# A change to a kernel

A Trainium2 kernel in Tile. Each change is traced through the code before it is run; then its result is given, and at the end why.

## The inputs

From the reference program:

~~~python
D_MODEL = 1024
BATCH = 1
SEQ = 512
DEPTH = 2
CHUNK = 64
N_A_LAYERS = DEPTH // 2
N_B_LAYERS = DEPTH - N_A_LAYERS
EPS = 1e-6
MA_HEADS = 8
MA_QK = 64
MA_V = D_MODEL // MA_HEADS
MA_CONV = 4
MA_QK_COLS = 2 * MA_HEADS * MA_QK
MA_PROJ = MA_QK_COLS + 2 * D_MODEL + 2 * MA_HEADS
SB_HEADS = 16
SB_DIM = D_MODEL // SB_HEADS
SB_BLOCK = 128
PEER_HEADS = 8
PEER_NKEYS = 128
PEER_EXPERTS = PEER_NKEYS * PEER_NKEYS
PEER_QDIM = 256
PEER_TOPK = 16
PEER_BLOCK = 128
kernel_name = 'hybrid_mlstm_stickbreaking_peer'
_drawn_inputs = setup_inputs
def setup_inputs(seed: int = 0) -> dict:
    key = jax.random.key(seed)
    ks = jax.random.split(key, 24)
    f32 = jnp.float32
    d = D_MODEL
    def nrm(k, shape, scale):
        return jax.random.normal(k, shape, f32) * scale
    def gain(k, shape):
        return 1.0 + 0.02 * jax.random.normal(k, shape, f32)
    if_base = jnp.concatenate([jnp.zeros((MA_HEADS,), f32), jnp.linspace(3.0, 6.0, MA_HEADS, dtype=f32)])
    return {
        'x': nrm(ks[0], (BATCH, SEQ, d), 1.0),
        'c': nrm(ks[1], (BATCH, d), 1.0),
        'ada_w': nrm(ks[2], (DEPTH, d, 6 * d), 0.5 * d ** -0.5),
        'ada_b': nrm(ks[3], (DEPTH, 6 * d), 0.01),
        'norm_mix_g': gain(ks[4], (DEPTH, d)),
        'norm_ffn_g': gain(ks[5], (DEPTH, d)),
        'ma_w_in': nrm(ks[6], (N_A_LAYERS, d, MA_PROJ), d ** -0.5),
        'ma_conv_w': nrm(ks[7], (N_A_LAYERS, MA_CONV, MA_QK_COLS), MA_CONV ** -0.5),
        'ma_b_if': if_base + nrm(ks[8], (N_A_LAYERS, 2 * MA_HEADS), 0.1),
        'ma_hnorm_g': gain(ks[9], (N_A_LAYERS, MA_HEADS, MA_V)),
        'ma_w_out': nrm(ks[10], (N_A_LAYERS, d, d), d ** -0.5),
        'kv_ada_w': nrm(ks[11], (d, 2 * d), 0.5 * d ** -0.5),
        'kv_ada_b': nrm(ks[12], (2 * d,), 0.01),
        'kv_norm_g': gain(ks[13], (d,)),
        'kv_w': nrm(ks[14], (d, 2 * d), d ** -0.5),
        'k_norm_g': gain(ks[15], (SB_DIM,)),
        'sb_w_q': nrm(ks[16], (N_B_LAYERS, d, d), d ** -0.5),
        'sb_q_norm_g': gain(ks[17], (N_B_LAYERS, SB_DIM)),
        'sb_w_out': nrm(ks[18], (N_B_LAYERS, d, d), d ** -0.5),
        'peer_w_q': nrm(ks[19], (DEPTH, d, PEER_HEADS * PEER_QDIM), d ** -0.5),
        'peer_sub_keys': nrm(ks[20], (DEPTH, 2, PEER_NKEYS, PEER_QDIM // 2), (PEER_QDIM // 2) ** -0.5),
        'peer_u': nrm(ks[21], (DEPTH, PEER_EXPERTS, d), d ** -0.5),
        'peer_v': nrm(ks[22], (DEPTH, PEER_EXPERTS, d), PEER_HEADS ** -0.5),
    }
def setup_inputs(seed=0):
    import zlib
    import numpy as np
    out = dict(_drawn_inputs(seed))
    spreads = {}
    factors = {'ada_b': 3.67,
     'norm_mix_g': 7.136,
     'norm_ffn_g': 4.581,
     'ma_hnorm_g': 8.0,
     'kv_ada_b': 8.0,
     'kv_norm_g': 8.0,
     'k_norm_g': 8.0,
     'sb_q_norm_g': 8.0}
    for name, (base, spread) in spreads.items():
        noise = np.random.default_rng([zlib.crc32(name.encode()), seed]).standard_normal(out[name].shape)
        drawn = base * np.exp(spread * noise) if base else spread * noise
        out[name] = __import__('jax').numpy.asarray(drawn.astype(out[name].dtype))
    for name, factor in factors.items():
        out[name] = (out[name] * factor).astype(out[name].dtype)
    return out
~~~

## The kernel

This version passes the check below. Parts that the changes do not touch are left out, as marked.

~~~python
from contextlib import ExitStack
import concourse.bass as bass
import concourse.tile as tile
from concourse import mybir
from concourse.masks import make_identity
F32 = mybir.dt.float32
F32R = mybir.dt.float32r
F16 = mybir.dt.float16
I32 = mybir.dt.int32
U32 = mybir.dt.uint32
AF = mybir.ActivationFunctionType
OP = mybir.AluOpType
AX = mybir.AxisListType
PSUM = bass.MemoryType.PSUM
DRAM = bass.MemoryType.DRAM
D = 1024
T = 512
KD = D // 128
EPS = 1e-6
NA = 128
LAYERS = 2
NGT = 1
ND = T - 128 * NGT
T0 = T - ND
NSUB = ND // 32
KPRE = 56
UROUTE = 230
UCHUNK = 22
RCHUNK = 2.2
KSB = 12
GSTEP = (6, 5, 4, 3, 2)
HLB = 4
CHUNK = 8
ROWS8 = ((0, 0), (0, 8), (1, 0), (2, 0))
NB4 = 13
NCAND = 8 * len(ROWS8) + 4 * NB4
GSCALE = 16384.0
MAGIC = 12582912.0
NEG = -3.0e38
TAP = None
def body(tc, nc, A, ctx):
    V, S, G, PE = nc.vector, nc.scalar, nc.gpsimd, nc.tensor
    const = ctx.enter_context(tc.tile_pool(name="const", bufs=1))
    xp = ctx.enter_context(tc.tile_pool(name="xp", bufs=1))
    wp = ctx.enter_context(tc.tile_pool(name="wp", bufs=3))
    dram = ctx.enter_context(tc.tile_pool(name="dram", bufs=1, space=DRAM))
    psA = ctx.enter_context(tc.tile_pool(name="psA", bufs=2, space=PSUM))
    def pp():
        return psA.tile([128, 512], F32, name="pp")
    cc = const.tile([128, KD], F32, name="cc")
    nc.sync.dma_start(cc, A["c"])
    csil = const.tile([128, KD], F32, name="csil")
    S.activation(csil, cc, AF.Silu)
    adab = const.tile([128, 14, KD], F32, name="adab")
    nc.sync.dma_start(adab[:, 0:12], A["ada_b"])
    nc.sync.dma_start(adab[:, 12:14], A["kv_ada_b"])
    mod = const.tile([128, 14, KD], F32, name="mod")
    gn = const.tile([128, 5, KD], F32, name="gn")
    nc.sync.dma_start(gn, A["gains"])
    geff = const.tile([128, 5, KD], F32, name="geff")
    ones = const.tile([128, 128], F32, name="ones")
    V.memset(ones, 1.0)
    eps = const.tile([128, 1], F32, name="eps")
    V.memset(eps, EPS)
    rt = const.tile([128, 4], F32, name="rt")
    scrap = const.tile([128, 1], F32, name="scrap")
    ident = const.tile([128, 128], F32, name="ident")
    make_identity(nc, ident)
    x = [xp.tile([128, T], F32, name=f"x{k}") for k in range(KD)]
    def hpair(pool):
        return [[pool.tile([128, T], F32R, name=f"h{a}{k}", bufs=1) for k in range(KD)] for a in "hl"]
    background = []
    def tick(n):
        for _ in range(min(n, len(background))):
            background.pop(0)()
    def split(hi, lo, src, eng):
        S.copy(hi, src)
        eng.tensor_tensor(lo, src, hi.bitcast(F32), op=OP.subtract)
    def wload(ap, eng):
        raw = wp.tile([128, 1024], F32, name="wraw")
        nc.sync.dma_start(raw, ap)
        hi = wp.tile([128, 1024], F32R, name="whi", bufs=HLB)
        lo = wp.tile([128, 1024], F32R, name="wlo", bufs=HLB)
        split(hi, lo, raw, eng)
        return hi, lo
    def proj(ps, w, h, t0=0):
        (hi, lo), (hh, hl) = w, h
        n = 0
        for k in range(KD):
            ws = slice(k * 128, (k + 1) * 128)
            for a, b in ((hi, hh), (hi, hl), (lo, hh)):
                PE.matmul(ps, a[:, ws], b[k][:, t0:T], start=n == 0, stop=n == 3 * KD - 1)
                n += 1
    def proj_v(ap, vt, pool, h, ticks=0):
        hh, hl = h
        for half in range(2):
            pv = [pool.tile([128, 512], F32, name=f"pv{t}", bufs=1) for t in range(4)]
            for kk in range(4):
                hi, lo = wload(ap[half, kk], G)
                tick(ticks)
                for k2 in range(2):
                    k = 2 * kk + k2
                    ws = slice(k2 * 512, (k2 + 1) * 512)
                    for t in range(4):
                        ts = slice(t * 128, (t + 1) * 128)
                        for i, (a, b) in enumerate(((hh, hi), (hh, lo), (hl, hi))):
                            PE.matmul(pv[t], a[k][:, ts], b[:, ws], start=k == 0 and i == 0, stop=k == KD - 1 and i == 2)
            for t in range(4):
                S.copy(vt[t][:, half * 512:(half + 1) * 512], pv[t])
    def ada(j, ap, pool, ring=None, flush=False):
        def start():
            acc[j] = pool.tile([128, 1024], F32, name="acc", bufs=2)
        def part(k):
            raw = ring[k % len(ring)] if ring else pool.tile([128, 1024], F32, name="araw", bufs=2)
            nc.sync.dma_start(raw, ap[k])
            if k == 0:
                V.tensor_scalar(acc[j], raw, csil[:, 0:1], None, op0=OP.mult)
            else:
                V.scalar_tensor_tensor(acc[j], raw, csil[:, k:k + 1], acc[j], op0=OP.mult, op1=OP.add)
        def end():
            ps = pp()
            for k in range(KD):
                PE.matmul(ps[:, k:k + 1], acc[j][:, k * 128:(k + 1) * 128], ones[:, 0:1], start=True, stop=True)
            V.tensor_tensor(mod[:, j], ps[:, 0:KD], adab[:, j], op=OP.add)
            if j in scale_of:
                gain(scale_of[j], j)
        def step(k):
            def run():
                if k == 0:
                    start()
                part(k)
                if k == KD - 1:
                    ends.append(end)
                if ends and (k == 3 or k == KD - 1 and flush):
                    ends.pop(0)()
            return run
        return [step(k) for k in range(KD)]
    acc, sums, ends = {}, {}, []
    scale_of = {1: 0, 4: 1, 7: 2, 10: 3, 13: 4}
    def gain(i, j):
        V.scalar_tensor_tensor(geff[:, i], mod[:, j], 1.0, gn[:, i], op0=OP.add, op1=OP.mult)
    def square(ss, k, pool, eng=None):
        if k == 0 and eng:
            sums[0] = pool.tile([128, T], F32, name="sqs", bufs=1)
            S.activation(sums[0], x[k], AF.Square)
            return
        sq = pool.tile([128, T], F32, name="sq", bufs=2)
        S.activation(sq, x[k], AF.Square)
        if eng and k < KD - 2:
            eng.tensor_tensor(sums[0], sums[0], sq, op=OP.add)
            return
        for a in ([sums[0]] if eng and k == KD - 2 else []) + [sq]:
            for t in range(4):
                PE.matmul(ss[:, t:t + 1], a[:, t * 128:(t + 1) * 128], ones[:, 0:1],
                          start=t == 0 and a is (sums[0] if eng else sq) and k == (KD - 2 if eng else 0),
                          stop=k == KD - 1 and t == 3)
    def sqrt_ahead():
        S.activation(scrap, eps, AF.Sqrt)
    def rstd(ss, pin=False):
        S.activation(rt, ss[:, 0:4], AF.Sqrt, bias=eps, scale=1.0 / D)
        r = V.reciprocal(rt, rt)
        if pin:
            tc.keep_in_program_order(r)
    def across(pool):
        pr = pp()
        for t in range(4):
            PE.matmul(pr[:, t * 128:(t + 1) * 128], rt[:, t:t + 1].to_broadcast([128, 128]), ident, start=True, stop=True)
        rr = pool.tile([128, T], F32, name="rr", bufs=1)
        V.tensor_copy(rr, pr)
        return rr
    def in_order():
        return tc.manual_schedule(engines={nc.vector.engine, nc.scalar.engine, nc.gpsimd.engine})
    def scaled(i, k, xa):
        S.activation(xa[k], x[k], AF.Copy, scale=geff[:, i, k:k + 1])
    def modulate(h, rr, i, xa, j, pool):
        for k in range(KD):
            u = pool.tile([128, T], F32, name="u", bufs=3)
            if k % 2:
                G.tensor_tensor(u, xa[k], rr, op=OP.mult)
            else:
                V.scalar_tensor_tensor(u, x[k], geff[:, i, k:k + 1], rr, op0=OP.mult, op1=OP.mult)
            sh = mod[:, j, k:k + 1]
            S.activation(h[0][k], u, AF.Identity, bias=sh)
            V.scalar_tensor_tensor(h[1][k], u, sh, h[0][k].bitcast(F32), op0=OP.add, op1=OP.subtract)
    def ada_of(l, j, pool, ring=None, flush=False):
        return ada(l * 6 + j, A["ada_w"][l, j], pool, ring, flush)
    def residual(e, ps, j):
        V.scalar_tensor_tensor(x[e], ps, mod[:, j, e:e + 1], x[e], op0=OP.mult, op1=OP.add)
    def out_proj(ap, j, h, pool, ticks=0):
        with tc.tile_pool(name="ss", bufs=1, space=PSUM) as sp:
            ss = sp.tile([128, 512], F32, name="ss")
            for e in range(KD):
                w = wload(ap[e], G)
                tick(ticks)
                ps = pp()
                proj(ps, w, h)
                residual(e, ps, j)
                square(ss, e, pool, G)
                if e == KD - 3:
                    sqrt_ahead()
            rstd(ss)
    def mlstm():
        with ExitStack() as st:
            keep = st.enter_context(tc.tile_pool(name="ml", bufs=1))
            s1 = st.enter_context(ExitStack())
            hin = s1.enter_context(tc.tile_pool(name="mlh", bufs=1))
            qk = [keep.tile([128, T], F32, name=f"qk{e}") for e in range(8)]
            vt = [keep.tile([128, D], F32, name=f"vt{t}") for t in range(4)]
            hx = hpair(hin)
            ahead = []
            with tc.tile_pool(name="nrm", bufs=1) as nrm:
                ss = pp()
                for k in range(KD):
                    square(ss, k, nrm)
                ms = ExitStack()
                ms.enter_context(tc.manual_schedule(engines={nc.tensor.engine, nc.vector.engine, nc.sync.engine}))
                for f in ada_of(0, 1, keep, vt):
                    f()
                rstd(ss)
                rr = across(nrm)
                for k in range(KD):
                    G.tensor_tensor(qk[k], x[k], rr, op=OP.mult)
                steps = ada_of(0, 0, keep, vt, True)
                for f in steps[:4]:
                    f()
                for k in range(KD):
                    S.activation(qk[k], qk[k], AF.Copy, scale=geff[:, 0, k:k + 1])
                for f in steps[4:]:
                    f()
                ahead += [wload(A["w_gate"], G), wload(A["w_qk"][0], G), wload(A["w_qk"][1], G)]
                for k in range(KD):
                    sh = mod[:, 0, k:k + 1]
                    S.activation(hx[0][k], qk[k], AF.Identity, bias=sh)
                    V.scalar_tensor_tensor(hx[1][k], qk[k], sh, hx[0][k].bitcast(F32), op0=OP.add, op1=OP.subtract)
                ms.close()
            for j in range(2, 6):
                background.extend(ada_of(0, j, keep))
            for j in range(2):
                background.extend(ada_of(1, j, keep))
            for j in range(2):
                background.extend(ada(12 + j, A["kv_ada_w"][j], keep, flush=j == 1))
            oc = keep.tile([128, 80], F32, name="oc")
            V.memset(oc, 0.0)
            V.memset(oc[:, 40:41], 1.0)
            cw = keep.tile([128, 8, 4], F32, name="cw")
            nc.sync.dma_start(cw, A["conv"])
            hg = keep.tile([128, 8], F32, name="hg")
            nc.sync.dma_start(hg, A["hnorm"])
            bif = keep.tile([8, 2], F32, name="bif")
            nc.sync.dma_start(bif, A["b_if"])
            sel = keep.tile([8, 8, 128], F32, name="sel")
# ... lines 252 to 254 left out
            row = early.enter_context(tc.tile_pool(name="mlrow", bufs=1))
            wk = early.enter_context(tc.tile_pool(name="mlc", bufs=2))
            if True:
                w = ahead.pop(0)
                ps = pp()
                proj(ps, w, hx)
                gi = row.tile([8, T], F32, name="gi")
                gf = row.tile([8, T], F32, name="gf")
# ... lines 263 to 266 left out
                lf = row.tile([8, T], F32, name="lf")
                S.activation(lf, gf, AF.Abs)
                S.activation(lf, lf, AF.Exp, scale=-1.0)
                S.activation(lf, lf, AF.Ln, bias=ones[0:8, 0:1])
                V.scalar_tensor_tensor(lf, gf, 0.0, lf, op0=OP.min, op1=OP.subtract)
                mt = row.tile([8, T], F32, name="mt")
                V.tensor_tensor_scan(mt, lf, gi, 0.0, OP.add, OP.max)
                bb = row.tile([8, T], F32, name="bb")
# ... lines 275 to 277 left out
                em = lf
                S.activation(em, mt, AF.Exp, scale=-1.0)
                rw = keep.tile([8, T], F32, name="rw")
                V.tensor_tensor(rw, bb, mt, op=OP.subtract)
                pairs = [(I, J) for I in range(4) for J in range(I, 4)]
                cb = row.tile([8, 10, 128], F32, name="cb")
                for n, (I, J) in enumerate(pairs):
                    if I == J:
                        s = slice(I * 128, (I + 1) * 128)
                        V.tensor_tensor(cb[:, n], gi[:, s], bb[:, s], op=OP.subtract)
                    else:
                        V.tensor_scalar(cb[:, n], cb[:, n - 1], bb[:, J * 128 - 1:J * 128], None, op0=OP.add)
            for e in range(8):
                w = ahead.pop(0) if ahead else wload(A["w_qk"][e], G)
                tick(2 if e > 1 else 0)
                ps = pp()
                proj(ps, w, hx)
                buf = wk.tile([128, T + 3], F32, name="cbuf")
                V.memset(buf[:, 0:3], 0.0)
                S.copy(buf[:, 3:T + 3], ps)
                cv = wk.tile([128, T], F32, name="cv")
# ... lines 299 to 306 left out
                PE.transpose(pc[:, 80 + J * 8:88 + J * 8], em[:, J * 128:(J + 1) * 128], ident[0:8, 0:8])
            cols = keep.tile([128, 14, 8], F32, name="cols")
            V.tensor_copy(cols.rearrange("p a b -> p (a b)"), pc[:, 0:112])
            early.close()
            wk = s1.enter_context(tc.tile_pool(name="mlw", bufs=2))
            with tc.tile_pool(name="mlpv", bufs=1, space=PSUM) as pvp:
                proj_v(A["w_v"], vt, pvp, hx, 3)
            og = [wk.tile([128, T], F32, name=f"og{e}", bufs=1) for e in range(8)]
            num = [keep.tile([128, T], F32, name=f"num{e}") for e in range(8)]
            def gate_steps():
                for e in range(8):
                    hi, lo = wload(A["w_o"][e], G)
                    ps = pp()
                    n = 0
                    for k in range(KD):
                        ws = slice(k * 128, (k + 1) * 128)
                        for a, b in ((hi, hx[0]), (hi, hx[1]), (lo, hx[0])):
                            PE.matmul(ps, a[:, ws], b[k], start=n == 0, stop=n == 3 * KD - 1)
                            n += 1
                            if n == 3 * KD:
                                S.copy(og[e], ps)
                            yield
            gates = gate_steps()
            def gate(n):
                for _ in range(n):
                    next(gates, None)
            with tc.tile_pool(name="mlps", bufs=1, space=PSUM) as pq:
                dn = pq.tile([40, T], F32, name="dn")
                def total(c, src):
                    PE.matmul(dn, oc[:, 40 - c:80 - c], src, start=c == 0, stop=c == 39)
                def rows_of(h):
                    rb = pq.tile([128, T], F32, name="rb", bufs=2)
                    PE.matmul(rb, sel[:, h], rw, start=True, stop=True)
                    return rb
                def scores_of(h, I):
                    e, r0 = h // 2, 64 * (h % 2)
                    rows = slice(r0, r0 + 64)
                    sp = pq.tile([128, T], F32, name="sp", bufs=2)
                    PE.matmul(sp[:, I * 128:T], qk[4 + e][rows, I * 128:I * 128 + 128], qk[e][rows, I * 128:T],
                              start=True, stop=True)
                    return sp
                def weights_of(h, I, rb, sp):
                    lo, s = I * 128, slice(I * 128, T)
                    Dm = wk.tile([128, T], F32, name="Dm")
                    for J in range(I, 4):
                        js = slice(J * 128, (J + 1) * 128)
                        n = pairs.index((I, J))
                        if I == J:
                            V.tensor_scalar(Dm[:, js], rb[:, js], cols[:, n, h:h + 1], 0.0, op0=OP.add, op1=OP.min)
                            S.activation(Dm[:, js], Dm[:, js], AF.Exp)
                        else:
                            S.activation(Dm[:, js], rb[:, js], AF.Exp, bias=cols[:, n, h:h + 1])
                    G.affine_select(Dm[:, lo:lo + 128], Dm[:, lo:lo + 128], pattern=[[1, 128]], compare_op=OP.is_ge,
                                    fill=0.0, base=0, channel_multiplier=-1)
                    Pm = wk.tile([128, T], F32, name=f"P{min(I, 1)}")
                    V.scalar_tensor_tensor(Pm[:, s], sp[:, s], 0.125, Dm[:, s], op0=OP.mult, op1=OP.mult)
                    return Pm
                ms = ExitStack()
                ms.enter_context(tc.manual_schedule(engines={nc.tensor.engine}))
                rb = rows_of(0)
                late = None
                for h in range(8):
                    tick(4)
                    pn = pq.tile([128, T], F32, name="pn")
                    sps = [scores_of(h, 0), scores_of(h, 1)]
                    P0 = None
                    for I in range(4):
                        Pm = weights_of(h, I, rb, sps[I])
                        gate(GSTEP[I])
                        if I == 0 and late:
                            total(32 + h - 1, late)
                        s = slice(I * 128, T)
                        PE.matmul(pn[:, s], vt[I][:, h * 128:(h + 1) * 128], Pm[:, s], start=I == 0, stop=I == 3)
                        if I < 2:
                            sps.append(scores_of(h, I + 2))
                        if I == 0:
                            P0 = Pm
                        else:
                            G.tensor_tensor(P0[:, s], P0[:, s], Pm[:, s], op=OP.add)
                    if h < 7:
# ... lines 387 to 390 left out
                    late = wk.tile([128, T], F32, name="cv")
# ... lines 392 to 396 left out
                rows2 = keep.tile([8, 2, T], F32, name="rows2")
# ... lines 398 to 403 left out
                dm = keep.tile([128, 4, 8], F32, name="dm")
# ... lines 405 to 415 left out
            keep2 = st.enter_context(tc.tile_pool(name="ml2", bufs=1))
            wk = st.enter_context(tc.tile_pool(name="mlw2", bufs=2))
            hout = hpair(keep2)
            with tc.tile_pool(name="mlps2", bufs=2, space=PSUM) as pq:
                for h in range(8):
                    rb = pq.tile([128, T], F32, name="rb")
# ... lines 422 to 424 left out
                    y = wk.tile([128, T], F32, name="cv")
                    V.tensor_tensor(y, num[h], rb, op=OP.mult)
                    split(hout[0][h], hout[1][h], y, (V, G)[h % 2])
            tick(len(background))
            out_proj(A["w_out"], 2, hout, wk)
    def stick():
        with ExitStack() as st:
            keep = st.enter_context(tc.tile_pool(name="sb", bufs=1))
            s1 = st.enter_context(ExitStack())
            hin = s1.enter_context(tc.tile_pool(name="sbh", bufs=1))
            wk = s1.enter_context(tc.tile_pool(name="sbw", bufs=2))
            hx = hpair(hin)
            hq = hpair(s1.enter_context(tc.tile_pool(name="sbq", bufs=1)))
            nrm = s1.enter_context(tc.tile_pool(name="sbn", bufs=1))
            kT = [keep.tile([128, T], F32, name=f"kT{e}") for e in range(8)]
            qT = [keep.tile([128, T], F32, name=f"qT{e}") for e in range(8)]
            for j in (2, 4, 3, 5):
                background.extend(ada_of(1, j, wk, flush=j == 5))
            with in_order():
                for k in range(1, KD, 2):
                    scaled(4, k, kT)
                rr = across(nrm)
                modulate(hx, rr, 4, kT, 12, nrm)
            g2 = keep.tile([128, 2], F32, name="g2")
            nc.sync.dma_start(g2, A["qk_gain"])
            V.tensor_scalar(g2[:, 1:2], g2[:, 1:2], 0.125, None, op0=OP.mult)
            oc = keep.tile([128, 2], F32, name="oc2")
# ... lines 452 to 454 left out
            vt = [keep.tile([128, D], F32, name=f"sv{t}") for t in range(4)]
            nq = keep.tile([128, 4, 16], F32, name="nq")
            rq = keep.tile([128, 4, 16], F32, name="rq")
            with tc.tile_pool(name="sbps", bufs=1, space=PSUM) as pq:
                ssk = pq.tile([128, 4, 16], F32, name="ssk")
                for e in range(8):
                    w = wload(A["w_k"][e], G)
                    tick(2 if e else 0)
                    ps = pp()
                    proj(ps, w, hx)
                    S.copy(kT[e], ps)
                    sq = wk.tile([128, T], F32, name="sq2")
                    S.activation(sq, kT[e], AF.Square)
                    for J in range(4):
                        PE.matmul(ssk[:, J, 2 * e:2 * e + 2], sq[:, J * 128:(J + 1) * 128], oc, start=True, stop=True)
                proj_v(A["kv_v"], vt, pq, hx, 1)
                for k in range(1, KD, 2):
                    scaled(2, k, qT)
                modulate(hq, rr, 2, qT, 6, nrm)
                rk = keep.tile([128, 4, 16], F32, name="rk")
                S.activation(rk, ssk, AF.Sqrt, bias=eps, scale=1.0 / 64.0)
                V.reciprocal(rk, rk)
                for e in range(8):
                    ps = pp()
                    rx = wk.tile([128, 4, 2, 64], F32, name="rx")
# ... lines 480 to 484 left out
                ssq = pq.tile([128, 4, 16], F32, name="ssq")
                for e in range(8):
                    w = wload(A["w_q"][e], G)
                    tick(2)
                    ps = pp()
                    proj(ps, w, hq)
                    S.activation(qT[e], ps, AF.Identity, scale=g2[:, 1:2])
                    sq = wk.tile([128, T], F32, name="sq2")
                    S.activation(sq, ps, AF.Square)
                    for J in range(4):
                        PE.matmul(ssq[:, J, 2 * e:2 * e + 2], sq[:, J * 128:(J + 1) * 128], oc,
                                  start=True, stop=True)
                S.activation(nq, ssq, AF.Sqrt, bias=eps, scale=1.0 / 64.0)
                V.reciprocal(rq, nq)
                V.tensor_scalar(nq, rq, -1.0, None, op0=OP.mult)
            tick(len(background))
            s1.close()
            wk = st.enter_context(tc.tile_pool(name="sbw2", bufs=2))
            oh, ol = hpair(wk)
            with tc.tile_pool(name="sbps2", bufs=1, space=PSUM) as pq:
                def scores(h):
# ... lines 506 to 508 left out
                    for J in range(4):
                        n = (J + 1) * 128
                        js = slice(J * 128, n)
                        z = pq.tile([128, T], F32, name="z", bufs=3)
                        PE.matmul(z[:, :n], qT[e][rows, js], kT[e][rows, :n], start=True, stop=True)
                        p = wk.tile([128, T], F32, name=f"p{J}")
                        m = wk.tile([128, T], F32, name="m", bufs=3)
                        S.activation(p[:, :n], z[:, :n], AF.Sigmoid, scale=rq[:, J, h:h + 1])
                        S.activation(m[:, :n], z[:, :n], AF.Sigmoid, scale=nq[:, J, h:h + 1])
                        G.affine_select(m[:, js], m[:, js], pattern=[[-1, 128]], compare_op=OP.is_gt, fill=1.0,
                                        base=0, channel_multiplier=1)
                        G.affine_select(p[:, js], p[:, js], pattern=[[-1, 128]], compare_op=OP.is_gt, fill=0.0,
                                        base=0, channel_multiplier=1)
                        ex = wk.tile([128, T + 1], F32, name="ex", bufs=3)
# ... lines 523 to 528 left out
                def mix(h, ps):
                    e, r0 = h // 2, 64 * (h % 2)
                    rows = slice(r0, r0 + 64)
                    aT = wk.tile([128, 4, T], F32, name="aT")
                    for J in range(4):
                        tp = pq.tile([128, 4, 128], F32, name="tp", bufs=2)
# ... lines 535 to 537 left out
                    po = pq.tile([128, T], F32, name="po")
                    for I in range(4):
                        s = slice(I * 128, T)
                        PE.matmul(po[:, s], vt[I][:, e * 128:(e + 1) * 128], aT[:, I, s], start=I == 0, stop=I == 3)
                    S.copy(oh[e][rows], po[rows])
                    V.tensor_tensor(ol[e][rows], po[rows], oh[e][rows].bitcast(F32), op=OP.subtract)
# ... lines 544 to 549 left out
    iota = const.tile([128, 128], F16, name="iota")
    G.iota(iota, pattern=[[1, 128]], base=0, channel_multiplier=0, allow_small_or_imprecise_dtypes=True)
    def bc(a, *dims):
        return a.to_broadcast([128, *dims])
    def top16(m, ix, s):
        V.max(m[:, 0:8], s)
        V.max_index(ix[:, 0:8], m[:, 0:8], s)
        V.match_replace(s, m[:, 0:8], s, NEG)
        V.max(m[:, 8:16], s)
        V.max_index(ix[:, 8:16], m[:, 8:16], s)
    def route(t, tv, ti, sc, gdst, out):
        cd = sc.tile([128, 8, NCAND], F32, name="cd")
# ... lines 562 to 568 left out
        gt = sc.tile([128, 8, 16], F32, name="gt")
        px = sc.tile([128, 8, 16], U32, name="px")
# ... lines 571 to 573 left out
        eg = sc.tile([128, 8, 16], F32, name="eg")
# ... lines 575 to 578 left out
        def small(name, dt=F32):
            return sc.tile([128, 128], dt, name=name)
        def floor(dst, src, step):
            V.tensor_scalar(dst, src, 1.0 / step, -0.5 + 0.5 / step, op0=OP.mult, op1=OP.add)
            V.tensor_scalar(dst, dst, MAGIC, None, op0=OP.add)
            V.tensor_scalar(dst, dst, MAGIC, None, op0=OP.subtract)
# ... lines 585 to 593 left out
        V.tensor_scalar(up, pf, 32.0, None, op0=OP.is_ge)
        yield 0.2
        V.tensor_scalar(d, f8, 1.0, 0.0, op0=OP.subtract, op1=OP.max)
# ... lines 597 to 599 left out
        V.tensor_tensor(e, e, up, op=OP.mult)
        yield 0.2
        V.tensor_tensor(ii, d, e, op=OP.add)
        yield 0.2
        V.tensor_scalar(e, f8, 1.0, 8.0, op0=OP.is_equal, op1=OP.mult)
# ... lines 605 to 607 left out
        V.tensor_tensor(d, d, e, op=OP.add)
# ... lines 609 to 611 left out
        V.tensor_tensor(e, e, d, op=OP.subtract)
        yield 0.2
        V.tensor_tensor(e, e, up, op=OP.mult)
        yield 0.2
        V.tensor_tensor(jj, d, e, op=OP.add)
        yield 0.2
        t16 = sc.tile([128, 16, 16], F16, name="t16")
# ... lines 619 to 621 left out
        for n, src in enumerate((ii, jj)):
            pd = sc.tile([128, 128, 2], F16, name="pd")
            V.tensor_copy(pd, bc(src[:, :, None], 128, 2))
            yield 0.2
            eq = sc.tile([128, 128, 16], F16, name="eq", bufs=1)
# ... lines 627 to 641 left out
        sm = sc.tile([128, 8], F32, name="sm")
        V.tensor_reduce(sm, eg, axis=AX.X, op=OP.add)
# ... lines 644 to 647 left out
        yield 0.2
        out.extend(res)
    def peer(l):
        U, Vw, Ur, Vr = A["u"][l], A["v"][l], A["u_rows"][l], A["v"][l].rearrange("a p d -> (a p) d")
        Gd = dram.tile([NSUB, 128, 128 * 32], F32, name=f"g{l}")
        with ExitStack() as st:
            kp = st.enter_context(tc.tile_pool(name="pk", bufs=1))
            ap = st.enter_context(tc.tile_pool(name="pact", bufs=2))
            htok = [kp.tile([128, D], F32, name=f"htok{i}") for i in range(NGT)]
            pidx = [kp.tile([128, 128], I32, name=f"pidx{i}") for i in range(NGT)]
            pg = [kp.tile([128, 128], F32, name=f"pg{i}") for i in range(NGT)]
            spill = [kp.tile([128, ND], F32, name=f"sp{a}") for a in range(KSB)]
            spd = [dram.tile([128, ND], F32, name=f"spd{l}_{a}") for a in range(KSB, KPRE)]
            h = hpair(kp)
            with tc.tile_pool(name="pnrm", bufs=1) as nrm:
                xa = [nrm.tile([128, T], F32, name=f"xa{k}") for k in range(KD)]
                with in_order():
                    for k in range(1, KD, 2):
                        scaled(l * 2 + 1, k, xa)
                    rr = across(nrm)
                    modulate(h, rr, l * 2 + 1, xa, l * 6 + 3, nrm)
            h0 = [kp.tile([128, KD, 128], F32, name=f"h0{i}") for i in range(NGT)]
            for i in range(NGT):
# ... lines 671 to 673 left out
            def act_steps(a, ga):
                hi, lo = wload(U[a], G)
                ps = pp()
                n = 0
                for k in range(KD):
                    ws = slice(k * 128, (k + 1) * 128)
                    for p, q in ((hi, h[0]), (hi, h[1]), (lo, h[0])):
                        PE.matmul(ps[:, :ND], p[:, ws], q[k][:, T0:T], start=n == 0, stop=n == 3 * KD - 1)
                        n += 1
                        if n == 3 * KD:
                            S.activation(ga, ps[:, :ND], AF.Gelu)
                        yield
            def act(a, ga):
                for _ in act_steps(a, ga):
                    pass
            def early_acts():
                for a in range(KPRE):
                    if a < KSB:
                        yield from act_steps(a, spill[a])
                    else:
                        ga = ap.tile([128, ND], F32, name="ga")
                        yield from act_steps(a, ga)
                        nc.scalar.dma_start(spd[a - KSB], ga)
            with ExitStack() as s1:
                pq = s1.enter_context(tc.tile_pool(name="pps", bufs=1, space=PSUM))
                lst = s1.enter_context(tc.tile_pool(name="plst", bufs=1))
                tv = [lst.tile([128, 16, 16], F32, name=f"tv{t}") for t in range(4)]
                ti = [lst.tile([128, 16, 16], U32, name=f"ti{t}") for t in range(4)]
                with tc.tile_pool(name="pq", bufs=2) as sc:
                    keys = sc.tile([128, 2, 128], F32, name="keys", bufs=1)
                    nc.sync.dma_start(keys, A["keys"][l])
                    for e in range(16):
# ... lines 706 to 708 left out
                        qf = sc.tile([128, T], F32, name="qf")
                        S.copy(qf, ps)
                        sp = pq.tile([128, 4, 128], F32, name="sp", bufs=2)
                        for t in range(4):
                            PE.matmul(sp[:, t], qf[:, t * 128:(t + 1) * 128], keys[:, e % 2], start=True, stop=True)
                        sf = sc.tile([128, 4, 128], F32, name="sf", bufs=4)
# ... lines 715 to 717 left out
                sc = s1.enter_context(tc.tile_pool(name="psc", bufs=1))
                gp = s1.enter_context(tc.tile_pool(name="pg", bufs=2))
                i4 = bc(iota.rearrange("p (a b) -> p a b", b=2)[:, None], CHUNK, 64, 2)
                def pairs(o):
                    return o.rearrange("p t (a b) -> p t a b", b=2)
                acts = early_acts()
                def run(n):
                    for _ in range(n):
                        next(acts, None)
                s1.enter_context(tc.manual_schedule(engines={nc.tensor.engine, nc.vector.engine}))
                def routed(t):
                    gg = sc.tile([128, 128], F32, name="gg")
                    keys = []
                    yield from route(t, tv[t], ti[t], sc, gg, keys)
                    tp = pq.tile([128, 3, 128], F32, name="tp")
                    for i, s in enumerate((*keys, gg)):
                        PE.transpose(tp[:, i], s, ident)
                    aT, bT, gh, gl = (lst.tile([128, 128, 2], F16, name=n, bufs=2) for n in ("aT", "bT", "gh", "gl"))
                    gs = sc.tile([128, 128], F32, name="gs")
                    yield 0.5
                    V.tensor_copy(aT, bc(tp[:, 0][:, :, None], 128, 2))
                    V.tensor_copy(bT, bc(tp[:, 1][:, :, None], 128, 2))
                    yield 0.7
                    V.tensor_scalar(gs, tp[:, 2], GSCALE, None, op0=OP.mult)
                    V.tensor_copy(gh, bc(gs[:, :, None], 128, 2))
                    V.tensor_tensor(gl, bc(gs[:, :, None], 128, 2), gh, op=OP.subtract)
                    heads[t] = aT, bT, gh, gl
                    yield 0.7
                def gathered(t):
                    keys = []
                    yield from route(t, tv[t], ti[t], sc, pg[t], keys)
                    V.scalar_tensor_tensor(pidx[t], keys[0], 128.0, keys[1], op0=OP.mult, op1=OP.add)
                    yield 0.2
                def advance(gen, us):
                    while us > 0:
                        d = next(gen, None)
                        if d is None:
                            return
                        us -= d
                heads = {}
                gen = routed(NGT)
                advance(gen, 24)
                run(UROUTE)
                advance(gen, 1e9)
                for i in range(NGT):
                    for q in range(2):
                        ps = pp()
# ... lines 765 to 767 left out
                for t in range(NGT, 4):
                    gen = routed(t + 1) if t < 3 else gathered(0)
                    aT, bT, gh, gl = heads[t]
                    for sub in range(4):
                        stg = gp.tile([128, 128, 32], F32, name="stg")
                        for c in range(32 // CHUNK):
                            o = sub * 32 + c * CHUNK
                            def dup(s):
                                return bc(s[:, o:o + CHUNK][:, :, None, :], CHUNK, 64, 2)
                            oB = gp.tile([128, CHUNK, 128], F16, name="oB", bufs=3)
                            oA = gp.tile([128, CHUNK, 128], F16, name="oA", bufs=1)
                            oH = gp.tile([128, CHUNK, 128], F16, name="oH", bufs=3)
                            oL = gp.tile([128, CHUNK, 128], F16, name="oL", bufs=3)
                            V.tensor_tensor(pairs(oB), i4, dup(bT), op=OP.is_equal)
                            V.tensor_tensor(pairs(oA), i4, dup(aT), op=OP.is_equal)
                            V.tensor_tensor(pairs(oH), pairs(oA), dup(gh), op=OP.mult)
                            V.tensor_tensor(pairs(oL), pairs(oA), dup(gl), op=OP.mult)
                            advance(gen, RCHUNK)
                            run(UCHUNK)
                            for j in range(CHUNK // 4):
                                gps = pq.tile([128, 4, 128], F32, name="gps", bufs=2)
                                for i in range(4):
                                    n = 4 * j + i
                                    PE.matmul(gps[:, i], oB[:, n], oH[:, n], start=True, stop=False)
                                    PE.matmul(gps[:, i], oB[:, n], oL[:, n], start=False, stop=True)
                                k = c * CHUNK + 4 * j
                                S.activation(stg[:, :, k:k + 4].rearrange("p a t -> p t a"), gps, AF.Copy,
                                             scale=1.0 / GSCALE)
                        nc.scalar.dma_start(Gd[(t - NGT) * 4 + sub], stg.rearrange("p a t -> p (a t)"))
                    advance(gen, 1e9)
                run(24 * KPRE)
            with ExitStack() as s1:
                yq = s1.enter_context(tc.tile_pool(name="py", bufs=1, space=PSUM))
                vp = s1.enter_context(tc.tile_pool(name="pv", bufs=2))
                nt = ND // 128
                y = [[yq.tile([128, 512], F32, name=f"y{t}_{d}") for d in range(2)] for t in range(nt)]
                pre, post = list(range(KPRE // 4)), list(range(KPRE // 4, NA // 4))
                order = []
                for n, g in enumerate(post):
                    order.append(g)
                    while pre and len(pre) > (KPRE // 4) * (1 - (n + 1) / len(post)):
                        order.append(pre.pop(0))
                order += pre
                uw = [vp.tile([128, 128], F32, name=f"uw{i}", bufs=1) for i in range(NGT)]
                yt = [vp.tile([128, D], F32, name=f"yt{i}", bufs=1) for i in range(NGT)]
                def gather(rows, i, n):
                    r = vp.tile([128, D], F32, name="rows", bufs=4)
                    tc.keep_in_program_order(G.indirect_dma_start(
                        out=r, out_offset=None, in_=rows,
                        in_offset=bass.IndirectOffsetOnAxis(ap=pidx[i][:, n:n + 1], axis=0)))
                    return r
                def gather_u(i, n):
                    r = gather(Ur, i, n)
                    V.scalar_tensor_tensor(r, r, 1.0, htok[i], op0=OP.mult, op1=OP.mult, accum_out=uw[i][:, n:n + 1])
                def gather_w(i):
                    S.activation(uw[i], uw[i], AF.Gelu)
                    V.tensor_tensor(uw[i], uw[i], pg[i], op=OP.mult)
                def gather_v(i, n):
                    r = gather(Vr, i, n)
                    if n == 0:
                        V.tensor_scalar(yt[i], r, uw[i][:, 0:1], None, op0=OP.mult)
                    else:
                        V.scalar_tensor_tensor(yt[i], r, uw[i][:, n:n + 1], yt[i], op0=OP.mult, op1=OP.add)
                todo = []
                for i in range(NGT):
                    todo += [(gather_u, i, n) for n in range(128)] + [(gather_w, i)] + [(gather_v, i, n) for n in range(128)]
                total, spread, step = len(todo), NA - KPRE - 2, 0
                flat = [4 * g + i for g in order for i in range(4)]
                gbs = {}
                def gload(g):
                    gbs[g] = vp.tile([128, NSUB, 128], F32, name="gb")
                    nc.sync.dma_start(gbs[g], Gd[:, :, g * 128:(g + 1) * 128].rearrange("s p c -> p s c"))
                def weights(a):
                    if a % 4 == 0:
                        gload(a // 4)
                    if a < KSB:
                        ga = spill[a]
                    else:
                        ga = ap.tile([128, ND], F32, name="ga")
                        if a < KPRE:
                            nc.sync.dma_start(ga, spd[a - KSB])
                        else:
                            act(a, ga)
                    W = vp.tile([128, ND], F32, name="W")
                    V.tensor_tensor(W.rearrange("p (s t) -> p s t", t=32), ga.rearrange("p (s t) -> p s t", t=32),
                                    gbs[a // 4][:, :, (a % 4) * 32:(a % 4) * 32 + 32], op=OP.mult)
                    Wh = vp.tile([128, ND], F32R, name="Wh")
                    Wl = vp.tile([128, ND], F32R, name="Wl")
# ... lines 856 to 858 left out
                for n, a in enumerate(flat):
                    vh, vl = wload(Vw[a], V)
                    Wh, Wl = nxt
                    if n + 1 < NA:
                        nxt = weights(flat[n + 1])
                        step += flat[n + 1] >= KPRE
                    while todo and len(todo) > total * (1 - step / spread):
                        f, *args = todo.pop(0)
                        f(*args)
                    for t in range(nt):
                        ts = slice(t * 128, (t + 1) * 128)
                        for i, (wa, vb) in enumerate(((Wh, vh), (Wh, vl), (Wl, vh))):
                            for d in range(2):
                                PE.matmul(y[t][d], wa[:, ts], vb[:, d * 512:(d + 1) * 512], start=n == 0 and i == 0,
                                          stop=n == NA - 1 and i == 2)
                for f, *args in todo:
                    f(*args)
# ... lines 876 to 879 left out
                for t in range(nt):
                    o = vp.tile([128, D], F32, name="rows", bufs=4)
# ... lines 882 to 884 left out
                for k in range(KD):
                    ps = pp()
                    for t in range(4):
                        PE.transpose(ps[:, t * 128:(t + 1) * 128], ys[t][:, k * 128:(k + 1) * 128], ident)
                    residual(k, ps, l * 6 + 5)
                    if l + 1 < LAYERS:
                        square(y[0][0], k, vp, (V, G)[k % 2])
                if l + 1 < LAYERS:
                    rstd(y[0][0])
    for k in range(KD):
        nc.sync.dma_start(x[k], A["x"][:, k])
    mlstm()
    if TAP: TAP("mix0", nc, x)
# ... lines 898 to 904 left out
def layout(inputs):
    import numpy as np
    I = {k: np.asarray(v) for k, v in inputs.items()}
    def cc(a):
        return np.ascontiguousarray(a)
    def wt(w):
        return cc(w.reshape(8, 128, w.shape[1] // 128, 128).transpose(2, 1, 0, 3).reshape(-1, 128, 1024))
    def wv(w):
        return cc(w.reshape(4, 2, 128, 2, 512).transpose(3, 0, 2, 1, 4).reshape(2, 4, 128, 1024))
    def col(g):
        return cc(g.reshape(-1, 8, 128).transpose(2, 0, 1))
# ... lines 916 to 920 left out
    out = {
# ... lines 922 to 927 left out
        "ada_w": cc(I["ada_w"].reshape(2, 8, 128, 6, 1024).transpose(0, 3, 1, 2, 4)),
        "kv_ada_w": cc(I["kv_ada_w"].reshape(8, 128, 2, 1024).transpose(2, 0, 1, 3)),
        "conv": cc(I["ma_conv_w"][0].reshape(4, 8, 128).transpose(2, 1, 0)),
        "hnorm": cc(I["ma_hnorm_g"][0].T),
        "b_if": cc(I["ma_b_if"][0].reshape(2, 8).T),
        "w_gate": wt(gate)[0],
        "w_qk": wt(win[:, 0:1024]),
        "w_v": wv(win[:, 1024:2048]),
        "w_o": wt(win[:, 2048:3072]),
        "w_out": wt(I["ma_w_out"][0]),
# ... lines 938 to 950 left out
def build(nc, arrays):
    A = {n: nc.dram_tensor("in_" + n, a.shape, mybir.dt.from_np(a.dtype), kind="ExternalInput").ap()
         for n, a in arrays.items()}
    A["out"] = nc.dram_tensor("out_x", (128, 8, 512), F32, kind="ExternalOutput").ap()
    for n in ("u", "u_rows", "v"):
        A[n] = [A[f"{n}{l}"] for l in range(LAYERS)]
    with tile.TileContext(nc, schedule_with_timeline_sim=True) as tc:
        with ExitStack() as ctx:
            body(tc, nc, A, ctx)
def kernel(**inputs):
    import numpy as np
    import concourse.bacc as bacc
    from concourse.bass_utils import run_bass_kernel_spmd as run
    arrays = layout(inputs)
    nc = bacc.Bacc("TRN2", target_bir_lowering=False, num_devices=1)
    build(nc, arrays)
    r = run(nc, [{"in_" + n: a for n, a in arrays.items()}], core_ids=[0])
    o = r.results[0]["out_x"]
    return np.ascontiguousarray(o.transpose(1, 0, 2).reshape(1024, 512).T)[None]
~~~

## The check

Each version is built for the chip and then run in the instruction-level simulator with its race detector on. The run must end, and the outputs must be finite and agree with the reference within bounds. A version can fail by a data race, a semaphore race, a deadlock, NaN or inf, wrong values, a read of memory that it has not written, or a refusal by the build. The simulator fills memory that was never written with NaN and refuses most reads of bytes that still belong to an earlier tile. Tile gives a tile its slot at its first write; tiles of one tag take their slots in the order in which the code first writes them, while other ready work may be reordered; a deadlock over slots is found when the kernel is built.

## Change 1, to the kernel above

~~~diff
--- before.py
+++ after.py
@@ -27,7 +27,7 @@
 UROUTE = 230
 UCHUNK = 22
 RCHUNK = 2.2
-KSB = 12
+KSB = 9
 GSTEP = (6, 5, 4, 3, 2)
 HLB = 4
 CHUNK = 8
@@ -109,12 +109,15 @@
                 S.copy(vt[t][:, half * 512:(half + 1) * 512], pv[t])
     def ada(j, ap, pool, ring=None, flush=False):
         def start():
-            acc[j] = pool.tile([128, 1024], F32, name="acc", bufs=2)
+            acc[j] = (apool[0] if pool is wp else pool).tile([128, 1024], F32, name="acc", bufs=1 if pool is wp else 2)
         def part(k):
-            raw = ring[k % len(ring)] if ring else pool.tile([128, 1024], F32, name="araw", bufs=2)
+            raw = ring[k % len(ring)] if ring else pool.tile([128, 1024], F32, name="wraw" if pool is wp else "araw",
+                                                             bufs=3 if pool is wp else 2)
             nc.sync.dma_start(raw, ap[k])
             if k == 0:
-                V.tensor_scalar(acc[j], raw, csil[:, 0:1], None, op0=OP.mult)
+                first = V.tensor_scalar(acc[j], raw, csil[:, 0:1], None, op0=OP.mult)
+                if j in (2, 8):
+                    tc.keep_in_program_order(first)
             else:
                 V.scalar_tensor_tensor(acc[j], raw, csil[:, k:k + 1], acc[j], op0=OP.mult, op1=OP.add)
         def end():
@@ -127,6 +130,8 @@
         def step(k):
             def run():
                 if k == 0:
+                    if ends and pool is wp:
+                        ends.pop(0)()
                     start()
                 part(k)
                 if k == KD - 1:
@@ -135,7 +140,7 @@
                     ends.pop(0)()
             return run
         return [step(k) for k in range(KD)]
-    acc, sums, ends = {}, {}, []
+    acc, sums, ends, apool = {}, {}, [], [None]
     scale_of = {1: 0, 4: 1, 7: 2, 10: 3, 13: 4}
     def gain(i, j):
         V.scalar_tensor_tensor(geff[:, i], mod[:, j], 1.0, gn[:, i], op0=OP.add, op1=OP.mult)
@@ -171,7 +176,7 @@
     def in_order():
         return tc.manual_schedule(engines={nc.vector.engine, nc.scalar.engine, nc.gpsimd.engine})
     def scaled(i, k, xa):
-        S.activation(xa[k], x[k], AF.Copy, scale=geff[:, i, k:k + 1])
+        tc.keep_in_program_order(S.activation(xa[k], x[k], AF.Copy, scale=geff[:, i, k:k + 1]))
     def modulate(h, rr, i, xa, j, pool):
         for k in range(KD):
             u = pool.tile([128, T], F32, name="u", bufs=3)
@@ -234,11 +239,7 @@
                     V.scalar_tensor_tensor(hx[1][k], qk[k], sh, hx[0][k].bitcast(F32), op0=OP.add, op1=OP.subtract)
                 ms.close()
             for j in range(2, 6):
-                background.extend(ada_of(0, j, keep))
-            for j in range(2):
-                background.extend(ada_of(1, j, keep))
-            for j in range(2):
-                background.extend(ada(12 + j, A["kv_ada_w"][j], keep, flush=j == 1))
+                background.extend(ada_of(0, j, keep, flush=j == 5))
             oc = keep.tile([128, 80], F32, name="oc")
             V.memset(oc, 0.0)
             V.memset(oc[:, 40:41], 1.0)
@@ -289,7 +290,7 @@
                         V.tensor_scalar(cb[:, n], cb[:, n - 1], bb[:, J * 128 - 1:J * 128], None, op0=OP.add)
             for e in range(8):
                 w = ahead.pop(0) if ahead else wload(A["w_qk"][e], G)
-                tick(2 if e > 1 else 0)
+                tick(2 if e else 0)
                 ps = pp()
                 proj(ps, w, hx)
                 buf = wk.tile([128, T + 3], F32, name="cbuf")
@@ -310,7 +311,7 @@
             early.close()
             wk = s1.enter_context(tc.tile_pool(name="mlw", bufs=2))
             with tc.tile_pool(name="mlpv", bufs=1, space=PSUM) as pvp:
-                proj_v(A["w_v"], vt, pvp, hx, 3)
+                proj_v(A["w_v"], vt, pvp, hx, 1)
             og = [wk.tile([128, T], F32, name=f"og{e}", bufs=1) for e in range(8)]
             num = [keep.tile([128, T], F32, name=f"num{e}") for e in range(8)]
             def gate_steps():
@@ -366,7 +367,7 @@
                 rb = rows_of(0)
                 late = None
                 for h in range(8):
-                    tick(4)
+                    tick(1)
                     pn = pq.tile([128, T], F32, name="pn")
                     sps = [scores_of(h, 0), scores_of(h, 1)]
                     P0 = None
@@ -755,6 +756,12 @@
                             return
                         us -= d
                 heads = {}
+                if l == 0:
+                    apool[0] = sc
+                    for j in range(2):
+                        background.extend(ada_of(1, j, wp))
+                    for j in range(2):
+                        background.extend(ada(12 + j, A["kv_ada_w"][j], wp, flush=j == 1))
                 gen = routed(NGT)
                 advance(gen, 24)
                 run(UROUTE)
@@ -783,6 +790,7 @@
                             V.tensor_tensor(pairs(oH), pairs(oA), dup(gh), op=OP.mult)
                             V.tensor_tensor(pairs(oL), pairs(oA), dup(gl), op=OP.mult)
                             advance(gen, RCHUNK)
+                            tick(1 if c != 1 else 0)
                             run(UCHUNK)
                             for j in range(CHUNK // 4):
                                 gps = pq.tile([128, 4, 128], F32, name="gps", bufs=2)
@@ -795,6 +803,7 @@
                                              scale=1.0 / GSCALE)
                         nc.scalar.dma_start(Gd[(t - NGT) * 4 + sub], stg.rearrange("p a t -> p (a t)"))
                     advance(gen, 1e9)
+                tick(len(background))
                 run(24 * KPRE)
             with ExitStack() as s1:
                 yq = s1.enter_context(tc.tile_pool(name="py", bufs=1, space=PSUM))
@@ -888,7 +897,7 @@
                         PE.transpose(ps[:, t * 128:(t + 1) * 128], ys[t][:, k * 128:(k + 1) * 128], ident)
                     residual(k, ps, l * 6 + 5)
                     if l + 1 < LAYERS:
-                        square(y[0][0], k, vp, (V, G)[k % 2])
+                        square(y[0][0], k, vp, G)
                 if l + 1 < LAYERS:
                     rstd(y[0][0])
     for k in range(KD):
~~~

### Trace

1. The diff, hunk by hunk.
 - `KSB` 12→9: three fewer `spill` tiles, three more DRAM tiles in `spd`.
 - `ada.start`/`part`: when `pool is wp`, `acc` comes from `apool[0]` with `bufs=1` and the raw tile uses tag "wraw" in `wp`. The `k == 0` vector op is pinned for j 2 and 8.
 - `step`: pops a pending `end` at `k == 0` when `pool is wp`. `apool` is added.
 - `scaled`: its ScalarE op is pinned.
 - `mlstm`: only j=2..5 are queued, with a flush on 5. Ticks become 2 for e≥1, 1 per `proj_v` load, 1 per head.
 - `peer`: at l=0 the j=6, 7, 12, 13 steps are queued; one tick per chunk except c=1; a final drain.
 - Last `square` call: always GpSimd.

2. Spill indices. `range(KSB, KPRE)` gives 47 DRAM tiles. In `early_acts`, a=8 writes `spill[8]`, a=9 writes `spd[0]`, and a=55 writes `spd[46]`. `weights` reads `spill[a]` for `a < KSB` and `spd[a - KSB]` for `a < KPRE`. Writer and reader share the constant, so every index matches. The "ga" tile is written by Gelu before `nc.scalar.dma_start(spd[a - KSB], ga)` reads it.

3. Space. ND = 512 − 128 = 384, so one `spill` tile is 1536 bytes per partition and three free 4608. The new `acc` in `psc` is 1024 × 4 = 4096 bytes with one slot. `spill` is in `kp`, live whenever `psc` is, so that phase falls by 512 bytes. "wraw" in `wp` keeps its shape [128, 1024] and its 3 slots. `mlstm`'s `keep` retains the same "acc" and "araw" tags. No phase's SBUF total grows, and PSUM pools are unchanged.

4. Does every `end` run in `mlstm`? j=1 appends its `end` at k=7; j=0 pops it at k=3 and flushes its own at k=7. Then j=2 appends at k=7, j=3 pops at its k=3, and so on. j=5 pops j=4's at k=3, then its own by `k == KD - 1 and flush`. `ends` is empty afterwards. The 32 steps are consumed as 14 (e=1..7), 8 (`proj_v`, 2×4 loads) and 8 (heads), which makes 30. `tick(len(background))` before `out_proj` takes the last 2. So mod 2 to 5 are written before `residual(e, ps, 2)` and before `peer(0)` reads 3 and 5 and the `geff` that 4 feeds.

5. Are mod 6, 7, 12, 13 complete before `stick`? The chunk loop runs 3 values of t × 4 `sub` × 4 c, and c=1 is skipped, giving 36 ticks for 32 steps; the final drain covers any rest. For j=6, k=7 appends `end`; the first step of j=7 finds `ends and pool is wp` and pops it before `start()`. k=3 then finds `ends` empty. The same occurs at j=12 and j=13, and j=13 flushes itself. `gain` runs for 7 (geff 2) and 13 (geff 4), which `stick` reads through `scaled(2, ...)` and `scaled(4, ...)`. The top-level calls near the end are left out in part; layer 0's feed-forward preceding `stick` follows from the residual flow and from `rstd(y[0][0])` at `l + 1 < LAYERS`.

6. The single `acc` slot: can the first write of j=7 overwrite data that j=6 still needs? The pop puts the eight matmuls reading `acc[6]` ahead of `start()`, and the key in `acc` differs, so `end` of 6 reads the right tile. The slot release waits for those matmuls. They need only vector work emitted on earlier ticks, plus earlier TensorE work. The closing condition is `if ends and pool is wp: ends.pop(0)()`.

7. Which pool is `apool[0]`? `sc` was rebound to `psc` before `apool[0] = sc`, and the "pq" pool of that name has closed. `psc` stays open until `s1` exits, after the drain. No step keeps `acc` past that point.

8. Does sharing "wraw" close a cycle? Take a middle trip. A tick loads an ada slice into slot n; `V.scalar_tensor_tensor` is next in vector program order. Slot n needs an earlier tile released: either an earlier ada read by the vector engine, or a U weight read by `S.copy` and `G.tensor_tensor`. Those need a `whi`/`wlo` slot, freed by matmuls of the act four loads back, emitted earlier. Those matmuls, in TensorE program order, can wait on `oB`, `oH`, `oL` of earlier chunks, produced by vector ops already ahead of this one. Every edge points backward in code, so no cycle forms.

9. `end` calls `pp()` in the middle of an act's accumulation. psA has 2 slots. The open act holds one bank; `end` needs the other, whose previous act finished with its Gelu emitted earlier. The "ga" target of that Gelu needs an earlier scalar DMA. `V.tensor_tensor(mod[:, j], ps[:, 0:KD], ...)` follows the matmuls immediately and frees the bank for the next act. Does `start=True` on the eight columns disturb the open group? The Trainium skill's PSUM page says the clear covers only the bank containing the output, and two live tiles occupy different banks. Within the bank each column is a complete group, and cleared bits leave data in place.

10. First writes versus `pp()` calls: in `act_steps`, `wload`, `pp()` and the first matmul all run in one `next` call. No tick can fall between the tile call and the first write, so tag order equals code order.

11. Pinned instructions. `keep_in_program_order` already takes a returned instruction in `gather`. The vector pin for j=2 falls on the tick at e=1, after `ms.close()`; for j=8 it falls in `stick` at e=1, outside `in_order()`. The pin in `scaled` sometimes nests inside `in_order()`, where ScalarE is already in program order, so within the region it asks for the same order. `scaled(2, k, qT)` is outside: program order requires earlier ScalarE copies, whose sources come from earlier projections. The printed lines give no cycle; how the builder treats the nested pin is not shown.

12. Earlier tick at e=1 in `mlstm`: the j=2 raw goes into `keep`'s "araw", and its `acc` needs `acc[1]` released, which the j=1 `end` did during j=0. The `vt` ring was read by j=0 and j=1 before `proj_v` copies into `vt`, an order carried by tile dependencies.

13. `square(..., G)`: `sums[0]` and `sq` are SBUF fp32, legal for GpSimd, which the skill's PSUM page bars only from PSUM. k=0 writes `sums[0]`, k=1..5 add, and k=6 starts the bank with `sums[0]` then adds `sq`; k=7 ends it. The sum's terms are unchanged, and each tag releases through Tile.

14. At l=1 `background` was emptied in `stick`, so the chunk ticks do nothing and `apool` is not touched.

15. No fault was found. The riskiest new access is the one-slot `acc` in `psc`, read by delayed matmuls; it is closed by the pop before `start()`. The remaining doubt is builder behaviour with the nested pin, or an unseen slot cycle. The forecast is that the version passes.

Verdict before the run: it passes the check (chance of passing: 84 in 100).

### Result

The version passed the check.

## Why change 1 passed

A near version deadlocked:

~~~text
DeadlockException: Deadlock detected!
Tile acc_4645 (needed by I-4648, InstTensorScalarPtr from kernel.py::118) is waiting for a slot of tag 'acc' (without tag= or offset=, a tile's tag is its name) of pool 'psc' (bufs=1); all of that tag's slots are held by acc_3863.
Tile wraw_4854 (needed by I-4855, InstDMACopy from kernel.py::81) is waiting for a slot of tag 'wraw' (without tag= or offset=, a tile's tag is its name) of pool 'wp' (bufs=3); all of that tag's slots are held by wraw_4646, wraw_4711, wraw_4834.
If the tiles on a line above must be live at the same time, raise bufs= for their tag or give some of them another tag.
  line 973, in kernel: build(nc, arrays)
[cut]
~~~

From that version to this one:

~~~diff
--- before.py
+++ after.py
@@ -131,4 +131,6 @@
             def run():
                 if k == 0:
+                    if ends and pool is wp:
+                        ends.pop(0)()
                     start()
                 part(k)
~~~

The easiest place to break is the single "acc" slot that the four moved adaLN jobs share: `bufs=1 if pool is wp else 2`. In `step`, a job's `end`, the last reader of its accumulator, is normally popped at `k == 3` of the following job. The following job's first write to its own accumulator comes at `k == 0`, on the vector engine, which `manual_schedule` keeps in program order there along with TensorE.

In this version `if ends and pool is wp: ends.pop(0)()` runs before `start()`. The matmuls that read the old accumulator are therefore written ahead of the next write to that slot, and every wait points backward in the code.

The near version lacks exactly those two lines. Its message shows acc_4645 waiting for the only slot of 'acc' in 'psc', held by acc_3863. The likely cycle: the freeing matmuls stood three ticks later on TensorE, behind acts and chunk matmuls. Those needed later vector work, queued behind the blocked write, and 'wraw' slots, all three of which the message also reports as held. The rule that tiles of a tag wait for a released slot comes from the message; the code supplies the order. Nothing was run on a chip.

The trace in hindsight. Step 6 decided it: it named the one-slot accumulator and closed it with the pop before `start()`, which is exactly what the near version lacks. Step 8 also treated the shared 'wraw' tag that the message names second. Step 6's "need only" leaves out the PSUM bank from `pp()`, freed by an earlier ScalarE Gelu, which step 9 then adds. The recounts hold: 47 spilled tiles, 30 ticks plus 2 in `mlstm`, 36 chunk ticks for 32 steps, 512 bytes freed.

The result settles step 11's doubt about the pin nested inside `in_order()`, and the fear of an unseen slot cycle. Step 5 rested partly on left-out top-level calls for layer 0's feed-forward preceding `stick`. Step 11's reading of what the pin demands was a guess about the builder.

To carry over. When a double-buffered accumulator is cut to one slot, check that its last reader is written in the code before the next tile's first write, above all where the engines are held in program order.
